# Mixture-of-experts loop: the give step moves behind the way back and onto other PSUM banks, with the token transpose and its modulation pulled ahead of the further passes

A Trainium2 kernel in raw Bass, reviewed for correctness before it was run.

## The reference

~~~python
import math
import jax, jax.numpy as jnp
from jax import lax
import numpy as np
D_MODEL = 1024
BATCH = 1
SEQ = 256
DEPTH = 1
CHUNK = 64
Q_BLOCK = 128
DA_HEADS = 8
DA_HEAD_DIM = 64
SB_HEADS = 16
SB_HEAD_DIM = 64
DA_QK = DA_HEADS * DA_HEAD_DIM
DA_V = DA_HEADS * 2 * DA_HEAD_DIM
SB_W = SB_HEADS * SB_HEAD_DIM
IN_SIZES = (DA_QK, DA_QK, DA_QK, DA_QK, DA_V, SB_W, SB_W, SB_W, D_MODEL, D_MODEL)
IN_COLS = sum(IN_SIZES)
N_EXPERTS = 32
TOP_K = 4
D_EXPERT = D_MODEL
SWIGLU_LIMIT = 7.0
SWIGLU_ALPHA = 1.702
EXPERT_BLOCK = 256
EPS = 1e-6
kernel_name = "hybrid_diffattn_stickbreak_moe_adaln"
def rms_norm(x, g):
    x32 = x.astype(jnp.float32)
    y = x32 * lax.rsqrt(jnp.mean(x32 * x32, axis=-1, keepdims=True) + EPS)
    return (y * g.astype(jnp.float32)).astype(x.dtype)
def alibi_slopes(n_heads):
    return jnp.asarray([2.0 ** (-8.0 * (i + 1) / n_heads) for i in range(n_heads)], jnp.float32)
def to_qblocks(a):
    b, s, h, d = a.shape
    return a.reshape(b, s // Q_BLOCK, Q_BLOCK, h, d).transpose(1, 0, 3, 2, 4)
def from_qblocks(a):
    nb, b, h, qb, d = a.shape
    return a.transpose(1, 0, 3, 2, 4).reshape(b, nb * qb, h, d)
def differential_attention(q1, q2, k1, k2, v, lam):
    s_len = q1.shape[1]
    scale = 1.0 / math.sqrt(DA_HEAD_DIM)
    k1t = k1.astype(jnp.float32).transpose(0, 2, 1, 3)
    k2t = k2.astype(jnp.float32).transpose(0, 2, 1, 3)
    vt = v.astype(jnp.float32).transpose(0, 2, 1, 3)
    slopes = alibi_slopes(DA_HEADS)
    kpos = jnp.arange(s_len)
    def step(args):
        qa, qb, bi = args
        qpos = bi * Q_BLOCK + jnp.arange(Q_BLOCK)
        allowed = (kpos[None, :] // CHUNK) <= (qpos[:, None] // CHUNK)
        dist = jnp.abs(qpos[:, None] - kpos[None, :]).astype(jnp.float32)
        bias = -slopes[:, None, None] * dist[None]
        s1 = jnp.einsum('bhqd,bhkd->bhqk', qa, k1t) * scale + bias
        s2 = jnp.einsum('bhqd,bhkd->bhqk', qb, k2t) * scale + bias
        s1 = jnp.where(allowed, s1, -jnp.inf)
        s2 = jnp.where(allowed, s2, -jnp.inf)
        w = jax.nn.softmax(s1, axis=-1) - lam * jax.nn.softmax(s2, axis=-1)
        return jnp.einsum('bhqk,bhkd->bhqd', w, vt)
    nb = s_len // Q_BLOCK
    out = lax.map(step, (to_qblocks(q1.astype(jnp.float32)), to_qblocks(q2.astype(jnp.float32)),
                         jnp.arange(nb)))
    return from_qblocks(out)
def stick_breaking_attention(q, k, v):
    s_len = q.shape[1]
    scale = 1.0 / math.sqrt(SB_HEAD_DIM)
    kt = k.astype(jnp.float32).transpose(0, 2, 1, 3)
    vt = v.astype(jnp.float32).transpose(0, 2, 1, 3)
    kpos = jnp.arange(s_len)
    def step(args):
        qb, bi = args
        qpos = bi * Q_BLOCK + jnp.arange(Q_BLOCK)
        strict = kpos[None, :] < qpos[:, None]
        z = jnp.einsum('bhqd,bhkd->bhqk', qb, kt) * scale
        log1m = jnp.where(strict, -jax.nn.softplus(z), 0.0)
        suffix = lax.cumsum(log1m, axis=3, reverse=True) - log1m
        a = jnp.where(strict, jnp.exp(jax.nn.log_sigmoid(z) + suffix), 0.0)
        return jnp.einsum('bhqk,bhkd->bhqd', a, vt)
    nb = s_len // Q_BLOCK
    out = lax.map(step, (to_qblocks(q.astype(jnp.float32)), jnp.arange(nb)))
    return from_qblocks(out)
def token_mixer(h, layer, w_in, lam_q1, lam_k1, lam_q2, lam_k2, subln_g, w_pa, w_pb, w_o):
    b, s, _ = h.shape
    proj = h @ w_in
    offs = np.cumsum(IN_SIZES)[:-1].tolist()
    q1, q2, k1, k2, va, qs, ks, vs, ga, gb = jnp.split(proj, offs, axis=-1)
    hd = (b, s, DA_HEADS, DA_HEAD_DIM)
    lam_init = 0.8 - 0.6 * math.exp(-0.3 * layer)
    lam = (jnp.exp(jnp.sum(lam_q1.astype(jnp.float32) * lam_k1.astype(jnp.float32)))
           - jnp.exp(jnp.sum(lam_q2.astype(jnp.float32) * lam_k2.astype(jnp.float32))) + lam_init)
    oa = differential_attention(q1.reshape(hd), q2.reshape(hd), k1.reshape(hd), k2.reshape(hd),
                                va.reshape(b, s, DA_HEADS, 2 * DA_HEAD_DIM), lam)
    oa = rms_norm(oa, subln_g) * (1.0 - lam_init)
    oa = oa.reshape(b, s, DA_V).astype(h.dtype)
    sd = (b, s, SB_HEADS, SB_HEAD_DIM)
    ob = stick_breaking_attention(qs.reshape(sd), ks.reshape(sd), vs.reshape(sd))
    ob = ob.reshape(b, s, SB_W).astype(h.dtype)
    merged = jax.nn.sigmoid(ga) * (oa @ w_pa) + jax.nn.sigmoid(gb) * (ob @ w_pb)
    return merged @ w_o
def moe_ffn(h, router_w, router_b, w_gu, b_gu, w_down, b_down):
    b, s, d = h.shape
    n = b * s
    t = h.reshape(n, d)
    logits = (t @ router_w + router_b).astype(jnp.float32)
    top_val, top_idx = lax.top_k(logits, TOP_K)
    gates = jax.nn.softmax(top_val, axis=-1)
    m = n * TOP_K
    e = top_idx.reshape(m)
    tok = jnp.arange(m) // TOP_K
    wts = gates.reshape(m)
    order = jnp.argsort(e, stable=True)
    e_s = e[order]
    counts = jnp.bincount(e, length=N_EXPERTS)
    padded = ((counts + EXPERT_BLOCK - 1) // EXPERT_BLOCK) * EXPERT_BLOCK
    pad_end = jnp.cumsum(padded)
    pad_start = pad_end - padded
    grp_start = jnp.cumsum(counts) - counts
    dest = pad_start[e_s] + (jnp.arange(m) - grp_start[e_s])
    n_blocks = -(-m // EXPERT_BLOCK) + N_EXPERTS
    n_slots = n_blocks * EXPERT_BLOCK
    slot_tok = jnp.full((n_slots,), n, jnp.int32).at[dest].set(tok[order].astype(jnp.int32))
    slot_w = jnp.zeros((n_slots,), jnp.float32).at[dest].set(wts[order])
    blk_exp = jnp.minimum(jnp.searchsorted(pad_end, jnp.arange(n_blocks) * EXPERT_BLOCK, side='right'),
                          N_EXPERTS - 1)
    t_pad = jnp.concatenate([t, jnp.zeros((1, d), t.dtype)], axis=0)
    xb = t_pad[slot_tok].reshape(n_blocks, EXPERT_BLOCK, d)
    def expert_block(args):
        xe, eid = args
        gu = xe @ w_gu[eid] + b_gu[eid]
        g, u = jnp.split(gu, 2, axis=-1)
        g = jnp.minimum(g, SWIGLU_LIMIT)
        u = jnp.clip(u, -SWIGLU_LIMIT, SWIGLU_LIMIT)
        act = (u + 1.0) * (g * jax.nn.sigmoid(SWIGLU_ALPHA * g))
        return act @ w_down[eid] + b_down[eid]
    yb = lax.map(expert_block, (xb, blk_exp))
    y = (yb.reshape(n_slots, d).astype(jnp.float32) * slot_w[:, None]).astype(t.dtype)
    out = jax.ops.segment_sum(y, slot_tok, num_segments=n + 1)[:n]
    return out.reshape(b, s, d)
def setup_inputs(seed: int = 0) -> dict:
    key = jax.random.key(seed)
    ks = jax.random.split(key, 24)
    f32 = jnp.float32
    D, E, F = D_MODEL, N_EXPERTS, D_EXPERT
    nrm = lambda k, shape, s: jax.random.normal(k, shape, f32) * s
    return {
        "x": nrm(ks[0], (BATCH, SEQ, D), 1.0),
        "c": nrm(ks[1], (BATCH, D), 1.0),
        "w_ada": nrm(ks[2], (DEPTH, D, 6 * D), 0.5 * D ** -0.5),
        "b_ada": nrm(ks[3], (DEPTH, 6 * D), 0.02),
        "norm1_g": 1.0 + nrm(ks[4], (DEPTH, D), 0.02),
        "w_in": nrm(ks[5], (DEPTH, D, IN_COLS), D ** -0.5),
        "lam_q1": nrm(ks[6], (DEPTH, DA_HEAD_DIM), 0.1),
        "lam_k1": nrm(ks[7], (DEPTH, DA_HEAD_DIM), 0.1),
        "lam_q2": nrm(ks[8], (DEPTH, DA_HEAD_DIM), 0.1),
        "lam_k2": nrm(ks[9], (DEPTH, DA_HEAD_DIM), 0.1),
        "subln_g": 1.0 + nrm(ks[10], (DEPTH, 2 * DA_HEAD_DIM), 0.02),
        "w_pa": nrm(ks[11], (DEPTH, DA_V, D), DA_V ** -0.5),
        "w_pb": nrm(ks[12], (DEPTH, SB_W, D), SB_W ** -0.5),
        "w_o": nrm(ks[13], (DEPTH, D, D), D ** -0.5),
        "norm2_g": 1.0 + nrm(ks[14], (DEPTH, D), 0.02),
        "router_w": nrm(ks[15], (DEPTH, D, E), D ** -0.5),
        "router_b": nrm(ks[16], (DEPTH, E), 0.01),
        "w_gu": nrm(ks[17], (DEPTH, E, D, 2 * F), D ** -0.5),
        "b_gu": nrm(ks[18], (DEPTH, E, 2 * F), 0.02),
        "w_down": nrm(ks[19], (DEPTH, E, F, D), F ** -0.5),
        "b_down": nrm(ks[20], (DEPTH, E, D), 0.02),
        "final_g": 1.0 + nrm(ks[21], (D,), 0.02),
    }
def reference(x, c, w_ada, b_ada, norm1_g, w_in, lam_q1, lam_k1, lam_q2, lam_k2, subln_g,
              w_pa, w_pb, w_o, norm2_g, router_w, router_b, w_gu, b_gu, w_down, b_down, final_g):
    for l in range(DEPTH):
        mod = (c @ w_ada[l] + b_ada[l])[:, None, :]
        sh1, sc1, g1, sh2, sc2, g2 = jnp.split(mod, 6, axis=-1)
        h = rms_norm(x, norm1_g[l]) * (1.0 + sc1) + sh1
        x = x + g1 * token_mixer(h, l, w_in[l], lam_q1[l], lam_k1[l], lam_q2[l], lam_k2[l],
                                 subln_g[l], w_pa[l], w_pb[l], w_o[l])
        h = rms_norm(x, norm2_g[l]) * (1.0 + sc2) + sh2
        x = x + g2 * moe_ffn(h, router_w[l], router_b[l], w_gu[l], b_gu[l], w_down[l], b_down[l])
    return rms_norm(x, final_g)
_drawn_inputs = setup_inputs
def setup_inputs(seed=0):
    import zlib
    import numpy as np
    out = dict(_drawn_inputs(seed))
    spreads = {}
    factors = {'norm1_g': 3.512,
     'lam_q1': 4.032,
     'lam_k2': 8.0,
     'subln_g': 10.862,
     'b_gu': 8.0,
     'b_down': 34.804,
     'final_g': 20.578,
     'norm2_g': 3.26,
     'router_b': 4.493}
    for name, (base, spread) in spreads.items():
        noise = np.random.default_rng([zlib.crc32(name.encode()), seed]).standard_normal(out[name].shape)
        drawn = base * np.exp(spread * noise) if base else spread * noise
        out[name] = __import__('jax').numpy.asarray(drawn.astype(out[name].dtype))
    for name, factor in factors.items():
        out[name] = (out[name] * factor).astype(out[name].dtype)
    return out
~~~

## The kernel before

This version passed the check below.

Parts that the change does not touch are left out, as marked.

~~~python
import math
from contextlib import ExitStack
import concourse.bass as bass
import numpy as np
from concourse import mybir
F32 = mybir.dt.float32
I32 = mybir.dt.int32
ALU = mybir.AluOpType
ACT = mybir.ActivationFunctionType
AX = mybir.AxisListType
P = 128
D = 1024
T = 256
KT = D // P
TT = T // P
DH = 64
DAH, SBH = 8, 16
CHUNKMASK = 64
NE, TOPK = 32, 4
EPS = 1e-6
LAM_INIT = 0.8 - 0.6 * math.exp(-0.3 * 0)
FAR = 1e30
LIMIT, ALPHA = 7.0, 1.702
CW = 512
ADA = 12
ADA_COLS = 2048
ADA_PARTS = 3
GROUPS = ([("in", g) for g in range(3)]
          + [group for g in range(3, 11) for group in (("in", g), ("ada", g + 1))] + [("in", g) for g in range(11, 16)]
          + [(w, half) for w in ("pa", "pb", "o") for half in range(2)])
POS = {group: n for n, group in enumerate(GROUPS)}
FILL = {group: n for n, group in enumerate(group for group in GROUPS if group[0] != "ada")}
VALUES = (4, 5, 10, 11)
CAP = 64
FCAP = 32
FURTHER_BLOCKS = (T - CAP) // FCAP
PAIRS = NE // 2
TOGETHER = NE // 2
# ... lines 39 to 49 left out
def build(nc, x, c, w_ada, b_ada, norm1_g, w_in, lam_q1, lam_k1, lam_q2, lam_k2, subln_g, w_pa, w_pb, w_o,
          norm2_g, router_w, router_b, w_gu, b_gu, w_down, b_down, final_g, out):
    ctx = ExitStack()
    with ctx:
        def sb(name, shape, dt=F32):
            return ctx.enter_context(nc.sbuf_tensor(name, shape, dt))
        def sem(name):
            return ctx.enter_context(nc.semaphore(name))
# ... lines 58 to 70 left out
        oa = gu_ring[:, 11, :].rearrange("p (t n) -> p t n", t=TT)
        xres = sb("xres", [P, TT, D])
        xn = sb("xn", [P, TT, D])
        scratch = sb("scratch", [P, 5120])
# ... lines 75 to 97 left out
        act_sb = part(512).rearrange("p (j a s) -> p j a s", j=4, a=2)
        x_raw, g_raw, u_raw, y_sb, g2b = part(512), part(512), part(512), part(512), part(512)
        lg, r_a, r_b = (scratch[:, 3072 + 64 * n:3136 + 64 * n].rearrange("p (t e) -> p t e", t=TT)
                        for n in range(3))
# ... lines 102 to 113 left out
        gated = sb("gated", [P, TT, 2, CAP])
        back = sb("back", [P, T])
        vec = sb("vec", [P, R_END])
        bgu = sb("bgu", [P, NE, 16])
# ... lines 118 to 136 left out
        passes = sb("passes", [1, 3, NE], I32)
        small = sb("small", [P, 8])
        first_of = ident[:, 0:P:32]
        vt = xn[0:R_END, 0, 0:P]
# ... lines 141 to 143 left out
        bank = [ctx.enter_context(nc.psum_tensor(f"bank{n}", [P, 512], F32)) for n in range(8)]
# ... lines 145 to 226 left out
        takenT_done = sem("takenT_done")
        xTe_ready = sem("xTe_ready")
        g_done = sem("g_done")
        raw_ready = sem("raw_ready")
# ... lines 231 to 237 left out
        y_ready = sem("y_ready")
        given_done = sem("given_done")
        given_added = sem("given_added")
        f_onehot = sem("f_onehot")
        f_gated = sem("f_gated")
# ... lines 243 to 271 left out
        USES = [7] * 4 + [8] * 4 + [0] * 8
        def ada_chunk(kt, a):
            chunk = down_ring[:, kt, :] if kt < 4 else gu_ring[:, 7 + kt, :]
            return chunk.rearrange("p (q n) -> p q n", q=2)[:, :, a * CW:(a + 1) * CW]
        def further_count(eng, expert):
            return eng.value_load(passes[0:1, 0, bass.ds(expert, 1)], min_val=0, max_val=FURTHER_BLOCKS)
        def further_passes(eng, expert, count, one_pass):
            with eng.If(count > 0):
                before_it = eng.value_load(passes[0:1, 1, bass.ds(expert, 1)], min_val=0, max_val=T * TOPK // FCAP)
                with eng.Fori(0, 2) as part:
                    with eng.If(count > part * (FURTHER_BLOCKS // 2)):
                        with eng.Fori(0, FURTHER_BLOCKS // 2) as n:
                            b = part * (FURTHER_BLOCKS // 2) + n
                            with eng.If(count > b):
                                one_pass(b, before_it + b)
        def turn_gate(half):
            return 24 + half + max(0, half - 3)
        def turn_oaT(n):
            return 28 + 2 * n
        def turn_pa(half):
            return 36 + half + (2 if half >= 2 else 0)
        def turn_g1b(n):
            return 38 + n
        TURN_G2B = 42
        EMPTIED_HT = KT
        block = ctx.enter_context(nc.Block())
        @block.sync
        def _(sp):
            def load_gu(expert, half, j):
                first = 8 * half + 2 * j
                sp.dma_start(gu_ring[:, first:first + 2, :].rearrange("p r n -> p (r n)"),
                             w_gu[0, bass.ds(expert, 1), j * 2 * P:(j + 1) * 2 * P, :]
                             .rearrange("a (p r) n -> p (a r n)", r=2)).then_inc(slot_in[first], 16)
            def load_down(expert, a):
                sp.dma_start(down_ring[:, 2 * a:2 * a + 2, :].rearrange("p s n -> p (s n)"),
                             w_down[0, bass.ds(expert, 1), a * 4 * P:(a + 1) * 4 * P, :]
                             .rearrange("a (p r) n -> p (a r n)", r=4)).then_inc(down_in[a], 16)
            def load_group_chunk(n, h):
                w, g = GROUPS[n]
                slot = group_slots(n)[h]
                sp.dma_start(group_chunk(n, h), weights[w][0, h * 512:(h + 1) * 512, g * CW:(g + 1) * CW]
                             .rearrange("(k p) n -> p k n", p=P)).then_inc(slot_in[slot], 16)
            weights = {"in": w_in, "pa": w_pa, "pb": w_pb, "o": w_o}
            for a in range(2):
                for kt in range(KT):
                    if (a, kt) == (0, 2):
                        for rows_, src in ((slice(R_C, R_N1), c[0, :].rearrange("(r f) -> r f", f=P)),
                                           (slice(R_N1, R_N2), norm1_g[0, :].rearrange("(r f) -> r f", f=P)),
                                           (slice(R_N2, R_ADA), norm2_g[0, :].rearrange("(r f) -> r f", f=P)),
                                           (slice(R_ADA, R_SUB), b_ada[0, :].rearrange("(r f) -> r f", f=P)),
                                           (slice(R_SUB, R_LQ), subln_g[0:1, :])):
                            sp.dma_start(xn[rows_, 0, 0:P], src).then_inc(small_in, 16)
                    sp.dma_start(ada_chunk(kt, a), w_ada[0, kt * P:(kt + 1) * P, 0:ADA_COLS]
                                 .rearrange("p (q n) -> p q n", q=2)[:, :, a * CW:(a + 1) * CW]).then_inc((ada_in, ada_late)[a][kt], 16)
                for n in range(2):
                    load_group_chunk(n, a)
            for n, (w, g) in enumerate(GROUPS):
                if n < 2:
                    continue
                if n == len(GROUPS) - 1:
                    sp.wait_ge(sbpv_done, SBH)
                    for half in range(2):
                        sp.dma_start(y_sb[64 * half:64 * half + NE, :], b_down[0, :, half * 512:(half + 1) * 512]
                                     ).then_inc(bdown_in, 16)
                    for a in range(2):
# ... lines 337 to 349 left out
                for h in range(2):
                    slot = group_slots(n)[h]
                    if w == "ada":
                        kt, cols = 2 * (g % 4) + h, slice(g // 4 * ADA_COLS, (g // 4 + 1) * ADA_COLS)
                        sp.dma_start(gu_ring[:, slot, :], w_ada[0, kt * P:(kt + 1) * P, cols]).then_inc(slot_in[slot], 16)
                    else:
                        load_group_chunk(n, h)
# ... lines 357 to 410 left out
            for tt in range(TT):
                sp.wait_ge(out_ready, tt + 1)
                sp.dma_start(out[0, tt * P:(tt + 1) * P, :], xres[:, tt, :]).then_inc(out_done, 16)
            sp.wait_ge(out_done, 16 * TT)
        @block.gpsimd
# ... lines 416 to 444 left out
        def _(act):
            own = Order(act, act_own)
            A = nc.scalar.activation
# ... lines 448 to 451 left out
            act.dma_start(vt_pairs[4:12, :], b_ada[0, M_SH2 * P:M_G2 * P].rearrange("(r f) -> r f", f=2 * P)
                          ).then_inc(pairs_in, 16)
            act.dma_start(xres[:, :, :], x[0, :, :].rearrange("(t p) n -> p t n", p=P)).then_inc(x_in, 16)
            nc.scalar.preload_act_table(ACT.Sqrt)
            act.wait_ge(x_in, 16)
            for tt in range(TT):
                A(hT[:, 4 * tt:4 * tt + 4, :], xres[:, tt, :].rearrange("p (k t) -> p k t", k=4), ACT.Square,
                  accum_out=stat[:, tt:tt + 1]).then_inc(sq_done, 1)
            act.wait_ge(ms_ready, 1)
# ... lines 461 to 550 left out
                    turned(s - 2)
                    turned(s - 1)
                if s % 2 == 0 and s < SBH:
                    keep_and_stop(s)
                    keep_and_stop(s + 1)
            act.wait_ge(g2b_done, 1)
            A(g2b, bank[TURN_G2B % 2][:, :], ACT.Copy).then_inc(emptied, 1)
            for tt in range(TT):
                act.wait_ge(xT_done, 5 + 2 * tt)
                A(x1T[:, 0:4, tt * P:(tt + 1) * P], bank[(2, 0)[tt]][:, :].rearrange("p (k t) -> p k t", k=4), ACT.Copy
                  ).then_inc(x1T_low, 1)
                act.wait_ge(x1_ready, 2 * tt + 2)
                A(xn[:, tt, :], xres[:, tt, :], ACT.Square, accum_out=stat[:, tt:tt + 1]).then_inc(sq_done, 1)
                act.wait_ge(ms_ready, 3 + tt)
                A(stat[:, 4 + tt:5 + tt], stat[:, 2 + tt:3 + tt], ACT.Sqrt).then_inc(root_ready, 1)
            for tt in range(TT):
                act.wait_ge(top_ready, tt + 1)
                A(r_b[:, tt, :], lg[:, tt, :], ACT.Exp, bias=small[:, tt:tt + 1]).then_inc(gexp_ready, 1)
            def copy_back(item):
                act.wait_ge(back_done, item + 2)
                A(back[:], bank[5][:, 0:T], ACT.Copy).then_inc(back_ready, 1)
            def by_pairs(columns):
                return columns.rearrange("s (b p r) -> s b r p", p=P, r=2)
            def by_fours(columns):
                return columns.rearrange("s (p j) -> s j p", j=4)
            def in_blocks(columns):
                return columns.rearrange("s (j p) -> s j p", p=P)
            def copy_taken(item):
                act.wait_ge(taken_done, item + 1)
                A(x_raw.rearrange("s (b r p) -> s b r p", b=2, r=2), by_pairs(bank[4][:, :]), ACT.Copy).then_inc(xraw_ready, 1)
            def expert(item):
                count = further_count(act, item)
                act.wait_ge(g_done, item + 1)
                A(in_blocks(g_raw), by_fours(bank[0][:, :]), ACT.Copy).then_inc(raw_ready, 1)
                act.wait_ge(gmin_ready, item + 1)
                A(sig, g_sb, ACT.Sigmoid, scale=ALPHA).then_inc(sig_ready, 1)
                act.wait_ge(gu_used, item * 8 + 8)
                A(in_blocks(u_raw), by_fours(bank[1][:, :]), ACT.Copy).then_inc(raw_ready, 1)
                copy_taken(item + 1)
                copy_back(item)
                further_passes(act, item, count, further)
            def further(b, k):
                act.wait_ge(f_taken, k + 1)
                A(in_blocks(f_x), bank[4][:, 0:2 * P].rearrange("s (p r) -> s r p", r=2), ACT.Copy).then_inc(f_xraw, 1)
                act.wait_ge(f_back_done, k + 1)
                A(f_back, bank[5][:, 0:T], ACT.Copy).then_inc(f_back_ready, 1)
                act.wait_ge(f_gu_done, k + 2)
                A(in_blocks(g_raw), by_fours(bank[0][:, :]), ACT.Copy).then_inc(f_raw, 1)
                act.wait_ge(f_gmin, k + 1)
                A(sig[:, :, :, 0:FCAP], g_sb[:, :, :, 0:FCAP], ACT.Sigmoid, scale=ALPHA).then_inc(f_sig, 1)
            copy_taken(0)
            copy_back(-1)
            act.wait_ge(passes_ready, 1)
            nc.scalar.preload_act_table(ACT.Sigmoid)
            with act.Fori(0, NE) as n:
                expert(n)
            A(small[:, 0:1], stat[:, 4:5], ACT.Sqrt)
            def final_root(tt):
                act.wait_ge(ms_ready, 5 + tt)
                A(stat[:, 4 + tt:5 + tt], stat[:, 2 + tt:3 + tt], ACT.Sqrt, scale=1.0 / D).then_inc(root_ready, 1)
            for n in range(4):
                tt, half = n // 2, slice(n % 2 * 512, (n % 2 + 1) * 512)
                act.wait_ge(given_added, NE * 4 + n + 1)
                A(xn[:, 1, half] if tt else scratch[:, half], xres[:, tt, half], ACT.Square, accum_out=osq[:, n:n + 1]
                  ).then_inc(sq_done, 1)
                if n == 2:
                    final_root(0)
            final_root(1)
        @block.vector
        def _(dve):
            own = Order(dve, dve_own)
            V = nc.vector
            def root_mean(n, tiles_done):
                dve.wait_ge(sq_done, 2 * tiles_done)
                V.tensor_scalar(stat[:, 2:4], stat[:, 0:2], 1.0 / D, EPS, ALU.mult, ALU.add).then_inc(ms_ready, 1)
                dve.wait_ge(root_ready, n)
                own.then(V.reciprocal(stat[:, 6:8], stat[:, 4:6]))
            dve.wait_ge(vecT_done, 1)
            V.tensor_copy(vec[:], bank[7][:, 0:R_END]).then_inc(vec_ready, 1)
            dve.wait_ge(vec_ready, 1)
            V.tensor_tensor(lam[:, 3:4], vec[:, R_LQ:R_LQ + 1], vec[:, R_LK:R_LK + 1], ALU.mult).then_inc(vec_ready, 1)
            V.tensor_scalar(nsub[:], vec[:, R_SUB:R_SUB + 1], 1.0 - LAM_INIT, None, ALU.mult).then_inc(vec_ready, 1)
            dve.wait_ge(pairsT_done, 1)
# ... lines 634 to 641 left out
            for tt in range(TT):
                V.tensor_scalar(xn[:, tt, :], xres[:, tt, :], stat[:, 6 + tt:7 + tt], None, ALU.mult
                                ).then_inc(xn_ready, 1)
            dve.wait_ge(lam_exp, 2)
# ... lines 646 to 688 left out
            SPAN = [slice(0, 128), slice(128, 384)]
# ... lines 690 to 779 left out
            for part_ in (slice(32, 64), slice(96, 128)):
                V.memset(y_sb[part_, :], 0.0)
            dve.wait_ge(emptied, EMPTIED_HT + turn_gate(7) + 1)
            for half in range(2):
# ... lines 784 to 798 left out
            def route(tt):
# ... lines 800 to 802 left out
                own.then(V.max(top8[:, tt, :], lg[:, tt, :]))
                V.tensor_scalar(small[:, tt:tt + 1], top8[:, tt, 0:1], -1.0, None, ALU.mult).then_inc(top_ready, 1)
                fourth = top8[:, tt, TOPK - 1:TOPK]
                own.then(V.tensor_scalar(sel[:, tt, :], lg[:, tt, :], fourth, None, ALU.is_gt))
                own.then(V.tensor_reduce(small[:, 2 + tt:3 + tt], sel[:, tt, :], AX.X, ALU.add))
                own.then(V.tensor_scalar(r_a[:, tt, :], lg[:, tt, :], fourth, None, ALU.is_equal))
                own.then(V.tensor_tensor_scan(r1[:, tt, 0:NE], r_a[:, tt, :], ones[:, 0:NE],
                                              small[:, 2 + tt:3 + tt], op0=ALU.add, op1=ALU.mult))
                own.then(V.scalar_tensor_tensor(r_a[:, tt, :], r1[:, tt, 0:NE], TOPK + 0.5, r_a[:, tt, :],
                                                op0=ALU.is_lt, op1=ALU.mult))
                V.tensor_tensor(sel[:, tt, :], sel[:, tt, :], r_a[:, tt, :], ALU.add).then_inc(sel_ready, 1)
                dve.wait_ge(sel_ready, tt + 1)
            def add_mixed(n):
                tt, cols = n // 2, slice((n % 2) * 512, (n % 2 + 1) * 512)
                dve.wait_ge(mixed_done, n + 1)
                if n >= 2:
                    dve.wait_ge(x1_ready, n - 1)
                own.then(V.tensor_tensor(tmp[:, n % 2, :], bank[(0, 1, 6, 7)[n]][:, :], g1b[:, cols], ALU.mult))
                V.tensor_tensor(xres[:, tt, cols], xres[:, tt, cols], tmp[:, n % 2, :], ALU.add).then_inc(x1_ready, 1)
            def rank(tt):
                dve.wait_ge(rank_done, tt + 1)
# ... lines 824 to 829 left out
            for tt in range(TT):
# ... lines 831 to 837 left out
                own.then(V.reciprocal(stat[:, 6 + tt:7 + tt], stat[:, 4 + tt:5 + tt]))
                V.tensor_scalar(xn[:, tt, :], xres[:, tt, :], stat[:, 6 + tt:7 + tt], None, ALU.mult
                                ).then_inc(xn_ready, 1)
                if tt == 0:
# ... lines 842 to 855 left out
            own.then(V.tensor_tensor(r_b[:], r_b[:], sel[:], ALU.mult))
            own.then(V.tensor_reduce(small[:, 4:6], r_b[:], AX.X, ALU.add))
            own.then(V.reciprocal(small[:, 6:8], small[:, 4:6]))
            V.memset(gated[:], 0.0)
            own.then(V.tensor_tensor(gates[:, :, 0:NE], r_b[:], small[:, 6:8].unsqueeze(2).to_broadcast([P, TT, NE]), ALU.mult))
            own.then(V.tensor_copy(gated[:, :, 0, 0:NE], gates[:, :, 0:NE]))
            V.tensor_copy(gated[:, :, 1, 0:NE], gates[:, :, 0:NE]).then_inc(gated_ready, 1)
            def pick(item):
                for tt in range(TT):
                    last = V.tensor_scalar(onehot[:, tt, :], iota[:], r1[:, tt, bass.ds(item, 1)], None, ALU.is_equal)
                    if tt == 0:
                        own.then(last)
                last.then_inc(onehot_ready, 1)
            def take(item):
                dve.wait_ge(takenT_done, item + 1)
                own.then(V.tensor_tensor(xT, blocks(6), wide(a2[:, :]), ALU.mult))
                V.tensor_tensor(xT, xT, wide(mod[:, M_SH2:M_SH2 + 8]), ALU.add).then_inc(xTe_ready, 1)
            def blocks(b):
                return bank[b][:, :].rearrange("p (j a s) -> p j a s", j=4, a=2)
            def wide(t):
                return t.rearrange("p (a j) -> p j a", a=2).unsqueeze(3).to_broadcast([P, 4, 2, CAP])
            dve.wait_ge(passes_done, 1)
            own.then(V.tensor_copy(passes_f[:].rearrange("p a e -> p (a e)"), bank[3][0:1, 0:2 * NE]))
            V.tensor_scalar(passes[:, 2, :], passes_f[:, 1, :], 1.0, None, ALU.add)
            V.tensor_copy(passes[:, 0:2, :], passes_f[:]).then_inc(passes_ready, 1)
            take(0)
            dve.wait_ge(bdown_in, 32)
            dve.wait_ge(emptied, EMPTIED_HT + TURN_G2B + 1)
            V.tensor_tensor(y_sb, y_sb, g2b, ALU.mult).then_inc(y_ready, 1)
            def add_given(item):
                for n in range(4):
                    tt, half = n // 2, n % 2
                    cols = slice(half * 512, (half + 1) * 512)
                    dve.wait_ge(given_done, item * 4 + (n + 5))
                    V.tensor_tensor(xres[:, tt, cols], xres[:, tt, cols], bank[4 + n][:, :], ALU.add
                                    ).then_inc(given_added, 1)
            def further_pick(expert, first, made):
                for tt in range(TT):
                    V.tensor_scalar(f_pick[:, tt, :], iota[:, 0:FCAP], first,
                                    r1[:, tt, bass.ds(expert, 1)], ALU.add, ALU.is_equal).then_inc(f_onehot, 1)
                dve.wait_ge(f_onehot, made * 2 + 2)
                for tt in range(TT):
                    V.tensor_scalar(f_gates[:, tt, :, :].rearrange("p a (k s) -> p (a k) s", k=2),
                                    f_pick[:, tt, :].unsqueeze(1).to_broadcast([P, 4, FCAP]),
                                    gates[:, tt, bass.ds(expert, 1)], None, ALU.mult).then_inc(f_gated, 1)
            def expert(item):
                bias = bgu[:, bass.ds(item, 1), :].rearrange("p e r -> p (e r)")
                dve.wait_ge(back_ready, item + 1)
                for tt in range(TT):
                    for a in range(2):
                        last = V.tensor_scalar(gated[:, tt, a, :], iota[:], r1[:, tt, bass.ds(item, 1)],
                                               gates[:, tt, bass.ds(item, 1)], ALU.is_equal, ALU.mult)
                        if 2 * tt + a < 3:
                            own.then(last)
                last.then_inc(gated_ready, 1)
                pick(item + 1)
                add_given(item - 1)
                count = further_count(dve, item)
                before_it = dve.value_load(passes[0:1, 1, bass.ds(item, 1)], min_val=0, max_val=T * TOPK // FCAP)
                further_pick(item, pass_start[:, 0:1], item + before_it)
                dve.wait_ge(gT_done, item + 1)
                own.then(V.tensor_tensor(g_sb, blocks(2), wide(bias[:, 0:8]), ALU.add))
                V.tensor_scalar(g_sb, g_sb, LIMIT, None, ALU.min).then_inc(gmin_ready, 1)
                dve.wait_ge(gmin_ready, item + 1)
                dve.wait_ge(sig_ready, item + 1)
                own.then(V.tensor_tensor(sig, sig, g_sb, ALU.mult))
                dve.wait_ge(uT_done, item + 1)
                for a in range(2):
                    u, u_bias = u_sb[:, :, a, :], bias[:, 8 + 4 * a:12 + 4 * a].unsqueeze(2).to_broadcast([P, 4, CAP])
                    own.then(V.tensor_tensor(u, blocks(3)[:, :, a, :], u_bias, ALU.add))
                    own.then(V.tensor_scalar(u, u, LIMIT, -LIMIT, ALU.min, ALU.max))
                    V.scalar_tensor_tensor(act_sb[:, :, a, :], u, 1.0, sig[:, :, a, :], op0=ALU.add, op1=ALU.mult
                                           ).then_inc(act_ready, 1)
                further_passes(dve, item, count, lambda b, k: further(item, b, k))
                take(item + 1)
                dve.wait_ge(down_used, item * 2 + 2)
                V.tensor_tensor(y_sb, bank[7][:, :], g2b, ALU.mult).then_inc(y_ready, 1)
            further_own = Order(dve, f_own)
            FURTHER = 1 + 1 + 1 + 1 + 1
            def further(expert, b, k):
                f = further_own
                dve.wait_ge(f_mark, k + 1)
                f.start_at(k * FURTHER)
                bias = bgu[:, bass.ds(expert, 1), :].rearrange("p e r -> p (e r)")
                def by_rows(t):
                    return t.rearrange("p (a j) -> p j a", a=2).unsqueeze(3).to_broadcast([P, 4, 2, FCAP])
                def by_quarters(t):
                    return t.rearrange("p (q c) -> p c q", c=2).unsqueeze(3).to_broadcast([P, 2, 4, FCAP])
                taken = bank[6][:, 0:KT * FCAP].rearrange("p (c q s) -> p c q s", c=2, q=4)
                raw = bank[2][:, :].rearrange("p (j f s) -> p j f s", j=4, f=4)
                g, u, sg = g_sb[:, :, :, 0:FCAP], u_sb[:, :, :, 0:FCAP], sig[:, :, :, 0:FCAP]
                dve.wait_ge(act_ready, expert * 2 + 2)
                dve.wait_ge(f_takenT, k + 1)
                f.then(V.tensor_tensor(f_xT, taken, by_quarters(a2[:, :]), ALU.mult))
                V.tensor_tensor(f_xT, f_xT, by_quarters(mod[:, M_SH2:M_SH2 + 8]), ALU.add).then_inc(f_xT_ready, 1)
                further_pick(expert, pass_start[:, bass.ds(b + 1, 1)], expert + k + 1)
                dve.wait_ge(f_guT_done, k + 1)
                f.then(V.tensor_tensor(g, raw[:, :, 0:2, :], by_rows(bias[:, 0:8]), ALU.add))
# ... lines 954 to 963 left out
                for n in range(4):
                    tt, half = n // 2, n % 2
                    cols = slice(half * 512, (half + 1) * 512)
                    dve.wait_ge(f_given, k * 4 + (n + 1))
                    V.tensor_tensor(xres[:, tt, cols], xres[:, tt, cols], bank[n][:, :], ALU.add).then_inc(f_added, 1)
                dve.wait_ge(f_added, k * 4 + 4)
                V.memset(small[:, 7:8], 0.0).then_inc(f_mark, 1)
            PER = 3 + 1 + 1 + 1 + 2 * 2 + 1
            start = own.steps
            dve.wait_ge(passes_ready, 1)
            V.memset(small[:, 7:8], 0.0).then_inc(f_mark, 1)
            V.memset(small[:, 6:7], 0.0).then_inc(f_gu_done, 1)
            with dve.Fori(0, NE) as n:
                own.start_at(n * PER + start)
                expert(n)
                assert own.steps == PER
            add_given(NE - 1)
            dve.wait_ge(fg_in, 16)
            for tt in range(TT):
# ... lines 983 to 987 left out
                dve.wait_ge(rec_ready, tt + 1)
                V.scalar_tensor_tensor(xres[:, tt, :], xres[:, tt, :], stat[:, 6 + tt:7 + tt], fgb,
                                       op0=ALU.mult, op1=ALU.mult).then_inc(out_ready, 1)
        @block.tensor
        def _(pe):
            M = nc.tensor.matmul
# ... lines 994 to 1017 left out
            def ada_columns(part_):
                pe.wait_ge(rows_ready, part_ + 1)
                for q in (0, 2):
                    in_pairs = 4 * part_ + q in (M_SH2 // 4, M_SC2 // 4)
                    for blk in range(4):
                        cols = slice(16 * part_ + 4 * q + blk, 16 * part_ + 4 * q + blk + 5, 4)
                        first = 2 * P * (blk // 2) + blk % 2
                        block_rows = rows[part_][:, first:first + 2 * P - 1:2] if in_pairs else rows[part_][:, blk * P:(blk + 1) * P]
                        last = M(bank[7][:, cols], block_rows, first_of[:, q:q + 2], start=True, stop=True)
                last.then_inc(cols_done, 1)
            pe.wait_ge(vec_ready, 4)
# ... lines 1029 to 1052 left out
            def project(g, h, b, turn):
# ... lines 1054 to 1059 left out
                if g in VALUES:
# ... lines 1061 to 1065 left out
                    return
                cols = slice((2 * h + b) * P, (2 * h + b + 1) * P)
                for kt in range(KT):
                    last = M(dst[:, b * T:(b + 1) * T], group_chunk(group, kt // 4)[:, kt % 4, cols],
                             hT[:, kt, :], start=kt == 0, stop=kt == KT - 1)
                if b:
                    last.then_inc(filled, 1)
            def differential(s):
# ... lines 1074 to 1093 left out
                if s >= 4:
# ... lines 1095 to 1098 left out
                    dst, wt = bank[4], da_wT[:, h % 2, :]
                    cols = slice(h * P, (h + 1) * P)
                    M(dst[:, 0:128], wt[:, 0:P], v_sb[:, 0, 0, cols], start=True, stop=True)
                    M(dst[:, 128:256], wt[:, P:2 * P], v_sb[:, 0, 0, cols], start=True, stop=False)
                    M(dst[:, 128:256], wt[:, 2 * P:3 * P], v_sb[:, 0, 1, cols], start=False, stop=True).then_inc(pv_done, 1)
            def project_rows(g, a):
                wait_group(pe, POS["in", g], a)
# ... lines 1106 to 1165 left out
            def heads_values(pair):
# ... lines 1167 to 1173 left out
                for n in range(2):
                    for i in range(2):
                        h = 2 * pair + i
                        dst = bank[6 + pair % 2][64 * i:64 * i + 64, :]
                        a, cols = sb_a[:, h % 3, :], slice(h * DH, (h + 1) * DH)
                        if n == 0:
                            M(dst[:, 0:256], v_sb[:, 1, 0, cols], a[:, 0:256], start=True, stop=False,
                              skip_group_check=True)
                        else:
                            M(dst[:, 128:256], v_sb[:, 1, 1, cols], a[:, 256:384], start=False, stop=True,
                              skip_group_check=True).then_inc(sbpv_done, 1)
            def stick_breaking(s):
# ... lines 1186 to 1254 left out
            def transpose_x1(tt, half, b):
                pe.wait_ge(x1_ready, 2 * tt + half + 1)
                for n in range(4):
                    first = half * 512 + (n // 2) * 2 * P + n % 2
                    last = nc.tensor.transpose(bank[b + half][:, n * P:(n + 1) * P],
                                               xres[:, tt, first:first + 2 * P - 1:2], ident[:])
                last.then_inc(xT_done, 1)
            def logits(tt, half):
# ... lines 1263 to 1298 left out
            logits(1, 1)
            def take(item, tiles=range(TT), early=False):
                if early:
                    pe.wait_ge(first_picked, 1)
# ... lines 1303 to 1309 left out
                    last.then_inc(taken_done, 1)
            def transposes(b, src):
                for j in range(4):
                    last = nc.tensor.transpose(bank[b][:, j * P:(j + 1) * P], src[:, j * P:(j + 1) * P], ident[:])
                return last
            def take_transposed(item):
                pe.wait_ge(xraw_ready, item + 1)
                transposes(6, x_raw).then_inc(takenT_done, 1)
            def way_back(item):
                pe.wait_ge(gated_ready, item + 2)
                for tt in range(TT):
                    last = nc.tensor.transpose(bank[5][:, tt * P:(tt + 1) * P],
                                               gated[:, tt, :, :].rearrange("p a s -> p (a s)"), ident[:])
                last.then_inc(back_done, 1)
            def give(item):
                pe.wait_ge(y_ready, item + 2)
                pe.wait_ge(back_ready, item + 2)
                for n in range(4):
                    tt, a = n // 2, n % 2
                    rows_ = slice(64 * a, 64 * a + 64)
                    M(bank[4 + n][:, :], back[rows_, tt * P:(tt + 1) * P], y_sb[rows_, :], start=True, stop=True
                      ).then_inc(given_done, 1)
            def expert(item, half, fills):
                count = further_count(pe, item)
                pe.wait_ge(xTe_ready, item + 1)
                def gate_up(kt, parts):
                    for f in parts:
                        a = f % 2
                        last = M(bank[f // 2][64 * a:64 * a + 64, :], xT[:, kt % 4, kt // 4, :],
                                 gu_ring[:, 8 * half + kt, f * 512:(f + 1) * 512],
                                 start=kt == 0, stop=kt == KT - 1, skip_group_check=True)
                    if f == 3:
                        last.then_inc(gu_used, 1)
                    elif kt == KT - 1:
                        last.then_inc(g_done, 1)
                for kt in range(KT):
                    if kt % 2 == 0:
                        pe.wait_ge(slot_in[8 * half + kt], fills * 16 + 16 * USES[8 * half + kt])
                    if kt < KT - 3:
                        gate_up(kt, range(4))
                    else:
                        gate_up(kt, (0, 1))
                    if kt == 1:
                        give(item - 1)
                gate_up(KT - 3, (2, 3))
                pe.wait_ge(raw_ready, item * 2 + 1)
                transposes(2, g_raw).then_inc(gT_done, 1)
                gate_up(KT - 2, (2, 3))
                gate_up(KT - 1, (2, 3))
                pe.wait_ge(given_added, item * 4 + 4)
                take(item + 1, (0,))
                pe.wait_ge(raw_ready, item * 2 + 2)
                transposes(3, u_raw).then_inc(uT_done, 1)
                take(item + 1, (1,))
                way_back(item)
                further_passes(pe, item, count, lambda b, k: further(item, half, fills, k))
                for kt in range(KT):
                    if kt == KT // 2:
                        take_transposed(item + 1)
                    if kt % (KT // 2) == 0:
                        pe.wait_ge(act_ready, item * 2 + (1 + 2 * kt // KT))
                    if kt % 4 == 0:
                        pe.wait_ge(down_in[kt // 4], item * 16 + 16)
                    for a in range(2):
                        last = M(bank[7][64 * a:64 * a + 64, :], act_sb[:, kt % 4, kt // 4, :],
                                 down_ring[:, kt // 2, (kt % 2) * D + a * 512:(kt % 2) * D + (a + 1) * 512],
                                 start=kt == 0, stop=kt == KT - 1, skip_group_check=True)
                    if kt % 4 == 3:
                        last.then_inc(down_used, 1)
            def further(expert, half, fills, k):
                pe.wait_ge(xraw_ready, expert + 2)
                pe.wait_ge(f_onehot, (expert + k) * 2 + 2)
                for tt in range(TT):
                    for q in range(4):
                        last = M(bank[4][FCAP * q:FCAP * (q + 1), 0:2 * P], f_pick[:, tt, :],
                                 xn[:, tt, q * 2 * P:(q + 1) * 2 * P], start=tt == 0, stop=tt == TT - 1,
                                 skip_group_check=True)
                last.then_inc(f_taken, 1)
                pe.wait_ge(f_gated, (expert + k) * 2 + 2)
                pe.wait_ge(back_ready, expert + 2)
                for tt in range(TT):
                    last = nc.tensor.transpose(bank[5][:, tt * P:(tt + 1) * P],
                                               f_gates[:, tt, :, :].rearrange("p a s -> p (a s)"), ident[:])
                last.then_inc(f_back_done, 1)
                pe.wait_ge(f_xraw, k + 1)
                for c in range(2):
                    last = nc.tensor.transpose(bank[6][:, c * P:(c + 1) * P], f_x[:, c * P:(c + 1) * P], ident[:])
                last.then_inc(f_takenT, 1)
                pe.wait_ge(f_mark, k + 1)
                pe.wait_ge(f_xT_ready, k + 1)
                for kt in range(KT):
                    for f in range(4):
# ... lines 1402 to 1406 left out
                transposes(2, g_raw).then_inc(f_guT_done, 1)
                pe.wait_ge(y_ready, expert + 1)
                pe.wait_ge(f_act, k + 1)
                for kt in range(KT):
                    if kt % 4 == 0:
                        pe.wait_ge(down_in[kt // 4], expert * 16 + 16)
                    for a in range(2):
                        row = 64 * a + FCAP * (kt % 2)
# ... lines 1415 to 1420 left out
                for n in range(4):
                    tt, a = n // 2, n % 2
                    rows_ = slice(64 * a, 64 * a + 64)
                    M(bank[n][:, :], f_back[rows_, tt * P:(tt + 1) * P], f_y[rows_, :], start=True, stop=True
                      ).then_inc(f_given, 1)
            take(0, (0,), early=True)
            keep_busy(3, 6)
            rank(1)
# ... lines 1429 to 1431 left out
            keep_busy(2, 6)
            take(0, (1,))
            pe.wait_ge(over_ready, 1)
            M(bank[3][0:1, 0:NE], over[:, FURTHER_BLOCKS:FURTHER_BLOCKS + 1], ident[0:NE, 0:NE], start=True, stop=True)
            M(bank[3][0:1, NE:2 * NE], over[:, FURTHER_BLOCKS:FURTHER_BLOCKS + 1], before[0:NE, 0:NE], start=True, stop=True).then_inc(passes_done, 1)
            way_back(-1)
            take_transposed(0)
            pe.wait_ge(passes_ready, 1)
            with pe.Fori(0, PAIRS) as n:
                for half in range(2):
                    expert(n * 2 + half, half, n + 1)
            give(NE - 1)
_INS = ["x", "c", "w_ada", "b_ada", "norm1_g", "w_in", "lam_q1", "lam_k1", "lam_q2", "lam_k2", "subln_g", "w_pa", "w_pb",
        "w_o", "norm2_g", "router_w", "router_b", "w_gu", "b_gu", "w_down", "b_down", "final_g"]
def kernel(**inputs):
# ... lines 1447 to 1450 left out
    for name in _INS:
        a = np.ascontiguousarray(inputs[name])
        arrays[f"in_{name}"] = a
        args.append(nc.dram_tensor(f"in_{name}", a.shape, mybir.dt.from_np(a.dtype), kind="ExternalInput").ap())
    args.append(nc.dram_tensor("out", (1, T, D), F32, kind="ExternalOutput").ap())
# ... lines 1456 to 1458 left out
~~~

## The change

The give matmuls of the previous expert no longer interrupt the gate/up stream. They run once the gate and up results have been evacuated, into banks 0, 1, 2 and 4, which are idle by then. The next expert's tokens are transposed and modulated before the further passes and the down projection, so its input is ready early. `given_added` now counts five per expert after an initial one. Its last step per expert tells the tensor engine that the vector engine has finished with the shared banks.

~~~diff
--- before.py
+++ after.py
@@ -292,8 +292,9 @@
             return 36 + half + (2 if half >= 2 else 0)
         def turn_g1b(n):
             return 38 + n
         TURN_G2B = 42
+        GIVEN = (0, 1, 2, 4)
         EMPTIED_HT = KT
         block = ctx.enter_context(nc.Block())
         @block.sync
         def _(sp):
@@ -567,8 +568,10 @@
                 act.wait_ge(top_ready, tt + 1)
                 A(r_b[:, tt, :], lg[:, tt, :], ACT.Exp, bias=small[:, tt:tt + 1]).then_inc(gexp_ready, 1)
             def copy_back(item):
                 act.wait_ge(back_done, item + 2)
+                if not isinstance(item, int):
+                    act.wait_ge(given_done, item * 4 + 4)
                 A(back[:], bank[5][:, 0:T], ACT.Copy).then_inc(back_ready, 1)
             def by_pairs(columns):
                 return columns.rearrange("s (b p r) -> s b r p", p=P, r=2)
             def by_fours(columns):
@@ -609,9 +612,9 @@
                 act.wait_ge(ms_ready, 5 + tt)
                 A(stat[:, 4 + tt:5 + tt], stat[:, 2 + tt:3 + tt], ACT.Sqrt, scale=1.0 / D).then_inc(root_ready, 1)
             for n in range(4):
                 tt, half = n // 2, slice(n % 2 * 512, (n % 2 + 1) * 512)
-                act.wait_ge(given_added, NE * 4 + n + 1)
+                act.wait_ge(given_added, NE * 5 + n + 2)
                 A(xn[:, 1, half] if tt else scratch[:, half], xres[:, tt, half], ACT.Square, accum_out=osq[:, n:n + 1]
                   ).then_inc(sq_done, 1)
                 if n == 2:
                     final_root(0)
@@ -878,17 +881,18 @@
             own.then(V.tensor_copy(passes_f[:].rearrange("p a e -> p (a e)"), bank[3][0:1, 0:2 * NE]))
             V.tensor_scalar(passes[:, 2, :], passes_f[:, 1, :], 1.0, None, ALU.add)
             V.tensor_copy(passes[:, 0:2, :], passes_f[:]).then_inc(passes_ready, 1)
             take(0)
+            V.memset(small[:, 6:7], 0.0).then_inc(given_added, 1)
             dve.wait_ge(bdown_in, 32)
             dve.wait_ge(emptied, EMPTIED_HT + TURN_G2B + 1)
             V.tensor_tensor(y_sb, y_sb, g2b, ALU.mult).then_inc(y_ready, 1)
             def add_given(item):
                 for n in range(4):
                     tt, half = n // 2, n % 2
                     cols = slice(half * 512, (half + 1) * 512)
                     dve.wait_ge(given_done, item * 4 + (n + 5))
-                    V.tensor_tensor(xres[:, tt, cols], xres[:, tt, cols], bank[4 + n][:, :], ALU.add
+                    V.tensor_tensor(xres[:, tt, cols], xres[:, tt, cols], bank[GIVEN[n]][:, :], ALU.add
                                     ).then_inc(given_added, 1)
             def further_pick(expert, first, made):
                 for tt in range(TT):
                     V.tensor_scalar(f_pick[:, tt, :], iota[:, 0:FCAP], first,
@@ -908,9 +912,8 @@
                         if 2 * tt + a < 3:
                             own.then(last)
                 last.then_inc(gated_ready, 1)
                 pick(item + 1)
-                add_given(item - 1)
                 count = further_count(dve, item)
                 before_it = dve.value_load(passes[0:1, 1, bass.ds(item, 1)], min_val=0, max_val=T * TOPK // FCAP)
                 further_pick(item, pass_start[:, 0:1], item + before_it)
                 dve.wait_ge(gT_done, item + 1)
@@ -925,10 +928,12 @@
                     own.then(V.tensor_tensor(u, blocks(3)[:, :, a, :], u_bias, ALU.add))
                     own.then(V.tensor_scalar(u, u, LIMIT, -LIMIT, ALU.min, ALU.max))
                     V.scalar_tensor_tensor(act_sb[:, :, a, :], u, 1.0, sig[:, :, a, :], op0=ALU.add, op1=ALU.mult
                                            ).then_inc(act_ready, 1)
+                take(item + 1)
+                add_given(item - 1)
                 further_passes(dve, item, count, lambda b, k: further(item, b, k))
-                take(item + 1)
+                V.memset(small[:, 6:7], 0.0).then_inc(given_added, 1)
                 dve.wait_ge(down_used, item * 2 + 2)
                 V.tensor_tensor(y_sb, bank[7][:, :], g2b, ALU.mult).then_inc(y_ready, 1)
             further_own = Order(dve, f_own)
             FURTHER = 1 + 1 + 1 + 1 + 1
@@ -1326,13 +1331,14 @@
                 pe.wait_ge(back_ready, item + 2)
                 for n in range(4):
                     tt, a = n // 2, n % 2
                     rows_ = slice(64 * a, 64 * a + 64)
-                    M(bank[4 + n][:, :], back[rows_, tt * P:(tt + 1) * P], y_sb[rows_, :], start=True, stop=True
+                    M(bank[GIVEN[n]][:, :], back[rows_, tt * P:(tt + 1) * P], y_sb[rows_, :], start=True, stop=True
                       ).then_inc(given_done, 1)
             def expert(item, half, fills):
                 count = further_count(pe, item)
                 pe.wait_ge(xTe_ready, item + 1)
+                pe.wait_ge(given_added, item * 5 + 1)
                 def gate_up(kt, parts):
                     for f in parts:
                         a = f % 2
                         last = M(bank[f // 2][64 * a:64 * a + 64, :], xT[:, kt % 4, kt // 4, :],
@@ -1348,25 +1354,21 @@
                     if kt < KT - 3:
                         gate_up(kt, range(4))
                     else:
                         gate_up(kt, (0, 1))
-                    if kt == 1:
-                        give(item - 1)
                 gate_up(KT - 3, (2, 3))
                 pe.wait_ge(raw_ready, item * 2 + 1)
                 transposes(2, g_raw).then_inc(gT_done, 1)
                 gate_up(KT - 2, (2, 3))
                 gate_up(KT - 1, (2, 3))
-                pe.wait_ge(given_added, item * 4 + 4)
-                take(item + 1, (0,))
+                take(item + 1)
                 pe.wait_ge(raw_ready, item * 2 + 2)
                 transposes(3, u_raw).then_inc(uT_done, 1)
-                take(item + 1, (1,))
                 way_back(item)
+                take_transposed(item + 1)
+                give(item - 1)
                 further_passes(pe, item, count, lambda b, k: further(item, half, fills, k))
                 for kt in range(KT):
-                    if kt == KT // 2:
-                        take_transposed(item + 1)
                     if kt % (KT // 2) == 0:
                         pe.wait_ge(act_ready, item * 2 + (1 + 2 * kt // KT))
                     if kt % 4 == 0:
                         pe.wait_ge(down_in[kt // 4], item * 16 + 16)
@@ -1377,8 +1379,10 @@
                     if kt % 4 == 3:
                         last.then_inc(down_used, 1)
             def further(expert, half, fills, k):
                 pe.wait_ge(xraw_ready, expert + 2)
+                pe.wait_ge(xTe_ready, expert + 2)
+                pe.wait_ge(given_added, expert * 5 + 5)
                 pe.wait_ge(f_onehot, (expert + k) * 2 + 2)
                 for tt in range(TT):
                     for q in range(4):
                         last = M(bank[4][FCAP * q:FCAP * (q + 1), 0:2 * P], f_pick[:, tt, :],
~~~

## The check

The check is the build for the chip, then a run in the instruction-level simulator with its race detector on. The run must end, and the outputs must be finite and agree with the reference within bounds. The ways it can end:

A. it passes
B. a data race: two accesses to the same memory (SBUF, PSUM or DRAM) that nothing orders, a PSUM bank conflict among them
C. a semaphore race: a wait that different increments can meet, or an increment or clear that is not ordered with a wait and can change what the wait sees
D. deadlock or hang: instructions wait on each other for ever, whether the build finds the cycle, the simulator stops, or the run times out
E. NaN or inf turns up in an output or on the way
F. wrong values: finite, but they differ from the reference by more than the check allows
G. a read of memory that was never written or still holds another tile's data, or an access out of bounds
H. the build refuses the kernel: no space, an operand or instruction that the hardware rules do not allow, or a check of the builder such as low-precision accumulation
I. the chip stops the program with an error

## The review, before the run

**Counts.** `given_added` gets 1 after `take(0)`, then 4 adds and 1 memset per trip.
- At the start of expert(i), `given_added, item * 5 + 1` means the adds of every earlier trip are complete, further passes included.
- In `further`, `expert * 5 + 5` is 1 + 5i + 4, so add_given(i-1) is done.
- ACT's final wait, `NE * 5 + n + 2`, is 1 + 160 + (n+1), so add n of the last give is done.
- `given_done` reaches 4i+4 after give(i-1). That matches `copy_back` and the last wait of add_given(i-1).

**PSUM banks that give(i-1) writes.**
- Bank 0: ACT's g copy is covered by `raw_ready, item * 2 + 1`.
- Bank 1: the u copy is covered by `raw_ready, item * 2 + 2`.
- Bank 2: DVE reads `blocks(2)`, then signals `gmin_ready`. ACT waits for that before the sigmoid and the u copy, so the second `raw_ready` carries the order.
- Bank 4: `take_transposed(item + 1)` waits for `xraw_ready` i+2, after ACT has read the taken rows.
- Without further passes, the next writers of all four in the loop wait at the top of expert(i+1).

**Other banks.**
- Bank 5: way_back(i) needs `gated_ready` i+2, and DVE produces that only after `back_ready` i+1.
- Bank 6: take(i) has read it before `xTe_ready` i+1. `further` now waits for `xTe_ready, expert + 2` before reusing it.
- Bank 7: the down matmuls follow give(i-1), which waited for `y_ready` i+1.

**SBUF reuse.**
- `back` still holds item i-1 when give reads it, because copy_back(i) waits for `given_done`. The Python test skips only copy_back(-1); loop values are not `int`.
- `xT` is overwritten only after `takenT_done` i+2, which follows all gate/up matmuls in PE order.
- `y_sb` is rewritten after `down_used`, which follows the give.
- `f_xT` is defined in lines left out. It must not share storage with `xT`, because `xT` now holds the next expert's tokens during further passes. Nothing shown suggests that it does.

**Deadlock.** PE runs take, u transposes, way_back, take_transposed, give. ACT runs copy_taken before the blocking copy_back, so `xraw_ready` arrives without the give. DVE's take(i+1) and add_given(i-1) wait only for PE work that precedes the further passes. Trip 0 needs `given_added` 1, `y_ready` 1 and `back_ready` 1, all produced before the loop. No cycle appears.

**Final give.** give(31) has no direct wait on add_given(30). It relies on `y_ready` 33, which a later DVE instruction raises. The last `xres` add takes its order from the same chain. In-order completion on DVE makes this sound. The earlier version already relied on that: `V.memset(gated[:], 0.0)` carries no signal of its own, yet PE reads its zero columns after `gated_ready`.

**Least trusted place.** The new `V.memset(small[:, 6:7], 0.0).then_inc(given_added, 1)` after `take(0)` is followed by `V.memset(small[:, 6:7], 0.0).then_inc(f_gu_done, 1)` before the loop. Only the y_sb multiply and the [7:8] memset lie between them. The waits between (`bdown_in`, `emptied`, `passes_ready`) do not cover the first memset. This is a write after write on one engine, with equal values and in program order. It is harmless on an in-order pipe, but a detector that demands a semaphore for every same-engine conflict would report it. The Trainium skill's VectorE page documents same-engine trouble for read-after-write, which is not this case.

**Numerics and shapes.** The same products and sums are formed; only the bank and the time change. A [128, 512] fp32 output fills one bank. `take` over the default `range(TT)` replaces the two halves.

Chances: A 54, B 31, C 3, D 4, E 1, F 4, G 1, H 1, I 1.

Forecast: A

## The result

The version failed with a data race.

~~~text
RaceCondition: Single-core race (core 0)
WRITE(small) without proper synchronization with prior op WRITE(small) which is DVE instruction #281, but this WRITE is only synchronized with DVE instructions through #279.
Prior Instruction I-1703 : DVE Memset out=[dt.float32@small_set+6:[[8, 128], [1, 1]]] mode=Const constant=0  update:S[given_added]++1
Current Instruction I-1709 : DVE Memset out=[dt.float32@small_set+6:[[8, 128], [1, 1]]] mode=Const constant=0  update:S[f_gu_done]++1
~~~

## The repair

A later version passed the same check. Against the failing version:

~~~diff
--- before.py
+++ after.py
@@ -876,19 +876,19 @@
             def blocks(b):
                 return bank[b][:, :].rearrange("p (j a s) -> p j a s", j=4, a=2)
             def wide(t):
                 return t.rearrange("p (a j) -> p j a", a=2).unsqueeze(3).to_broadcast([P, 4, 2, CAP])
             dve.wait_ge(passes_done, 1)
             own.then(V.tensor_copy(passes_f[:].rearrange("p a e -> p (a e)"), bank[3][0:1, 0:2 * NE]))
             V.tensor_scalar(passes[:, 2, :], passes_f[:, 1, :], 1.0, None, ALU.add)
             V.tensor_copy(passes[:, 0:2, :], passes_f[:]).then_inc(passes_ready, 1)
             take(0)
-            V.memset(small[:, 6:7], 0.0).then_inc(given_added, 1)
+            V.memset(small[:, 4:5], 0.0).then_inc(given_added, 1)
             dve.wait_ge(bdown_in, 32)
             dve.wait_ge(emptied, EMPTIED_HT + TURN_G2B + 1)
             V.tensor_tensor(y_sb, y_sb, g2b, ALU.mult).then_inc(y_ready, 1)
             def add_given(item):
                 for n in range(4):
                     tt, half = n // 2, n % 2
                     cols = slice(half * 512, (half + 1) * 512)
                     dve.wait_ge(given_done, item * 4 + (n + 5))
                     V.tensor_tensor(xres[:, tt, cols], xres[:, tt, cols], bank[GIVEN[n]][:, :], ALU.add
@@ -926,19 +926,20 @@
                 for a in range(2):
                     u, u_bias = u_sb[:, :, a, :], bias[:, 8 + 4 * a:12 + 4 * a].unsqueeze(2).to_broadcast([P, 4, CAP])
                     own.then(V.tensor_tensor(u, blocks(3)[:, :, a, :], u_bias, ALU.add))
                     own.then(V.tensor_scalar(u, u, LIMIT, -LIMIT, ALU.min, ALU.max))
                     V.scalar_tensor_tensor(act_sb[:, :, a, :], u, 1.0, sig[:, :, a, :], op0=ALU.add, op1=ALU.mult
                                            ).then_inc(act_ready, 1)
                 take(item + 1)
                 add_given(item - 1)
                 further_passes(dve, item, count, lambda b, k: further(item, b, k))
-                V.memset(small[:, 6:7], 0.0).then_inc(given_added, 1)
+                dve.wait_ge(given_added, item * 5 + 5)
+                V.memset(small[:, 4:5], 0.0).then_inc(given_added, 1)
                 dve.wait_ge(down_used, item * 2 + 2)
                 V.tensor_tensor(y_sb, bank[7][:, :], g2b, ALU.mult).then_inc(y_ready, 1)
             further_own = Order(dve, f_own)
             FURTHER = 1 + 1 + 1 + 1 + 1
             def further(expert, b, k):
                 f = further_own
                 dve.wait_ge(f_mark, k + 1)
                 f.start_at(k * FURTHER)
                 bias = bgu[:, bass.ds(expert, 1), :].rearrange("p e r -> p (e r)")
~~~

## Which parts matter

Each of these was run through the same check:

- only the part of the repair at lines 885 to 885 (from `V.memset(small[:, 6:7], 0.0).then_inc(given_added, 1)`) of the failing version: passed the check
- only the part of the repair at lines 935 to 935 (from `V.memset(small[:, 6:7], 0.0).then_inc(given_added, 1)`) of the failing version: failed with a data race, as before

## Why

The failing version adds a DVE instruction after `take(0)` whose only purpose is to carry an increment:

`V.memset(small[:, 6:7], 0.0).then_inc(given_added, 1)`

Before the expert loop an older instruction of the same kind was already there:

`V.memset(small[:, 6:7], 0.0).then_inc(f_gu_done, 1)`

Both write column 6 of `small`. The tool names exactly this pair. The prior instruction, I-1703, updates `given_added`. The current one, I-1709, updates `f_gu_done`. Both have the output `small_set+6`.

What lies between them in DVE's code is short:
- the waits `bdown_in` and `emptied`, then the `y_sb` multiply that raises `y_ready`;
- `dve.wait_ge(passes_ready, 1)`, which only covers the copy into `passes` before `take(0)`;
- `V.memset(small[:, 7:8], 0.0).then_inc(f_mark, 1)`, which touches another column.

DVE waits for neither `given_added` nor the later `y_ready` and `f_mark` here, and those are the increments that would show the new memset finished. `xTe_ready` would not show it, because the addition before the memset raises it. `bdown_in` is raised by DMAs and `emptied` by ACT for earlier work.

The last DVE instruction that DVE itself waited for is therefore the first multiply of `take(0)`, issued through `own.then`. After it come the addition that raises `xTe_ready`, and then the memset. That agrees with the message: synchronised through #279, conflicting write #281. This reading assumes that `Order.then` emits a wait after its instruction and that waits do not count in the # numbering. `Order` is in the lines left out.

The version before the change had one writer of column 6 in this stretch. The earlier writer of that column, `own.then(V.reciprocal(small[:, 6:8], small[:, 4:6]))`, is covered by its own wait.

The repair at line 885 moves the new memset to `small[:, 4:5]`. Run alone, it passes. It adds no ordering. It removes the shared bytes, so no conflict is left between these two instructions. As column 6 serves only as a dummy target in the code shown after the gates, separate targets are a real cure for the reported conflict. The earlier users of column 4, the `tensor_reduce` into `small[:, 4:6]` and the reciprocal that reads it, both went through `own.then`.

The repair at line 935 moves the memset in the loop to column 4 and adds `dve.wait_ge(given_added, item * 5 + 5)`. Run alone, it fails as before, because the two memsets before the loop still meet in column 6. It is not needed to pass. With line 885 alone, the memset in the loop still writes column 6 after the `f_gu_done` memset and after itself in the trip before. The check accepts this; the many `own.then` steps in each trip, and the wait on `gmin_ready`, fit that. In the full repair the wait makes DVE see its four adds finished (1 + 5i + 4) before it issues the fifth increment. No run above shows that this was required.

Keeping column 6 and adding `dve.wait_ge(given_added, 1)` before the `f_gu_done` memset should also order the pair (not run).

The rest of the change, the new banks, counts and order of steps, drew no objection in the run of line 885 alone.

## On a chip

Harm on a chip is unlikely: both instructions write the constant 0.0 to the same column, so the result is the same in either order, and no later reader of that column appears in the code shown. The Trainium skill's PSUM page also describes the VectorE queue as strict FIFO. This rests on the code shown and that page; no run on a chip is shown.

## The review in hindsight

The review found the exact pair, named it the least trusted place, and correctly said that the waits between "do not cover the first memset". It gave B 31 and then chose A.

The step that went wrong is the weighing after "It is harmless on an in-order pipe". That clause answers whether the values can be wrong, while the check includes a race detector. The same sentence says that a detector that demands a semaphore for every same-engine conflict would report the pair. The forecast took this detector not to be of that kind, and the review gives no support from the code for that. It set the skill page aside because that page speaks of read-after-write.

The code already spoke against the assumption. Successive dependent DVE steps are wrapped in `own.then`, and DVE waits for its own increments, as in `dve.wait_ge(vec_ready, 1)` and `dve.wait_ge(gmin_ready, item + 1)`.

Even a write after write has a step in between: `V.memset(gated[:], 0.0)` is followed by `own.then` on `gates` before the first copy into `gated`. The review cited that memset for another point, that a later signal covers it. For the `small` pair DVE waits on no such later signal, so by the review's own reasoning the pair stayed open.

## What to carry to other kernels

When a dummy instruction is added only to carry a semaphore increment, treat its target as a real write: list every other writer and reader of those bytes and find the wait between them. This race detector demands that ordering even for two writes of the same constant by DVE in program order. Here, moving the first `given_added` memset to a column apart from the `f_gu_done` memset was enough to pass the check.
